# A change to a kernel

A Trainium2 kernel in Tile. Each change is traced through the code before it is run; then its result is given, and at the end why.

## The inputs

From the reference program:

~~~python
D_MODEL = 2048
BATCH = 1
SEQ = 512
DEPTH = 1
HEAD_DIM = 128
A_Q_HEADS = 8
A_KV_HEADS = 2
A_GROUP = A_Q_HEADS // A_KV_HEADS
WINDOW = 128
A_BLOCK = 128
B_HEADS = 8
GRID_W = 64
WIN_H = 8
WIN_W = 16
Q_COL_BLOCK = 16
K_COL_SPAN = Q_COL_BLOCK + WIN_W
D_FF = 5632
CONV_W = 3
ROPE_THETA = 10000.0
EPS = 1e-6
NEG = -1e30
A_Q_DIM = A_Q_HEADS * HEAD_DIM
A_KV_DIM = A_KV_HEADS * HEAD_DIM
B_DIM = B_HEADS * HEAD_DIM
IN_SPLITS = [A_Q_DIM, A_KV_DIM, A_KV_DIM, B_DIM, B_DIM, B_DIM, D_MODEL, D_MODEL]
IN_COLS = sum(IN_SPLITS)
kernel_name = "hybrid_window_gqa_natten_convglu"
_drawn_inputs = setup_inputs
def setup_inputs(seed: int = 0) -> dict:
    key = jax.random.key(seed)
    ks = jax.random.split(key, 20)
    f32 = jnp.float32
    def nrm(k, shape, scale):
        return jax.random.normal(k, shape, f32) * scale
    L = DEPTH
    return {
        "x": jax.random.normal(ks[0], (BATCH, SEQ, D_MODEL), f32),
        "norm_mix": 1.0 + nrm(ks[1], (L, D_MODEL), 0.02),
        "w_in": nrm(ks[2], (L, D_MODEL, IN_COLS), D_MODEL ** -0.5),
        "a_q_norm": 1.0 + nrm(ks[3], (L, HEAD_DIM), 0.02),
        "a_k_norm": 1.0 + nrm(ks[4], (L, HEAD_DIM), 0.02),
        "a_sink": nrm(ks[5], (L, A_Q_HEADS), 0.5),
        "b_q_norm": 1.0 + nrm(ks[6], (L, HEAD_DIM), 0.02),
        "b_k_norm": 1.0 + nrm(ks[7], (L, HEAD_DIM), 0.02),
        "b_rpb": nrm(ks[8], (L, B_HEADS, 2 * WIN_H - 1, 2 * WIN_W - 1), 0.1),
        "w_branch_a": nrm(ks[9], (L, A_Q_DIM, D_MODEL), A_Q_DIM ** -0.5),
        "w_branch_b": nrm(ks[10], (L, B_DIM, D_MODEL), B_DIM ** -0.5),
        "w_out": nrm(ks[11], (L, D_MODEL, D_MODEL), D_MODEL ** -0.5),
        "norm_ffn": 1.0 + nrm(ks[12], (L, D_MODEL), 0.02),
        "w_up": nrm(ks[13], (L, D_MODEL, 2 * D_FF), D_MODEL ** -0.5),
        "conv_w": nrm(ks[14], (L, CONV_W, 2 * D_FF), CONV_W ** -0.5),
        "conv_b": nrm(ks[15], (L, 2 * D_FF), 0.01),
        "w_down": nrm(ks[16], (L, D_FF, D_MODEL), D_FF ** -0.5),
    }
def setup_inputs(seed=0):
    import zlib
    import numpy as np
    out = dict(_drawn_inputs(seed))
    spreads = {}
    factors = {'norm_mix': 8.0,
     'a_q_norm': 8.0,
     'a_k_norm': 8.0,
     'a_sink': 8.0,
     'b_q_norm': 8.0,
     'b_k_norm': 8.0,
     'b_rpb': 6.726,
     'norm_ffn': 3.904,
     'conv_b': 7.769}
    for name, (base, spread) in spreads.items():
        noise = np.random.default_rng([zlib.crc32(name.encode()), seed]).standard_normal(out[name].shape)
        drawn = base * np.exp(spread * noise) if base else spread * noise
        out[name] = __import__('jax').numpy.asarray(drawn.astype(out[name].dtype))
    for name, factor in factors.items():
        out[name] = (out[name] * factor).astype(out[name].dtype)
    return out
~~~

## The kernel

This version passes the check below. Parts that the changes do not touch are left out, as marked.

~~~python
import math
from collections import deque
from contextlib import ExitStack
from functools import partial
import concourse.bass as bass
import concourse.tile as tile
from concourse import mybir
from concourse.masks import make_identity
from concourse._compat import with_exitstack
F32 = mybir.dt.float32
F32R = mybir.dt.float32r
AF = mybir.ActivationFunctionType
ALU = mybir.AluOpType
AX = mybir.AxisListType
PSUM = bass.MemoryType.PSUM
P = 128
D = 2048
S = 512
NT = S // P
KD = D // P
D_FF = 5632
HD = 128
EPS = 1e-6
ISQ = 1.0 / math.sqrt(HD)
KEPT = (("gffn", 16), ("conv_w", 264), ("conv_b", 88))
# ... lines 26 to 31 stand in the diff
@with_exitstack
def trunk_kernel(
    ctx: ExitStack,
    tc: tile.TileContext,
    x_t, w_in, w_branch_a, w_branch_b, w_out, w_up, w_down,
    norm_mix, small_in, bias_b,
    out,
):
# ... lines 40 to 50 stand in the diff
    banks = {
        "mm": attp("pmm", 4, space=PSUM),
        "tr": attp("ptr", N_TR, space=PSUM),
    }
    def slot(dt=F32):
        return big.tile([P, S], dt, tag="s", name="s", bufs=N_SLOTS)
    def scratch():
        return tmp["p"].tile([P, S], F32, tag="t", name="t", bufs=tmp["n"])
    def bank(tag):
        return banks[tag].tile([P, S], F32, tag=tag, name=tag)
    def dma(dst, src):
        tc.keep_in_program_order(nc.sync.dma_start(dst, src))
    def mm(o, l, r, start, stop):
        nc.tensor.matmul(o, l, r, start=start, stop=stop, skip_group_check=True)
    gmix = const.tile([P, KD], F32, tag="gmix", name="gmix")
    dma(gmix, norm_mix)
    warm = const.tile([P, 1], F32, tag="warm", name="warm")
    nc.vector.memset(warm, 0.0)
    nc.scalar.activation(warm, warm, AF.Square)
    ident = const.tile([P, P], F32, tag="ident", name="ident")
    make_identity(nc, ident)
    mhalf = const.tile([P, 16], F32, tag="mhalf", name="mhalf")
    nc.gpsimd.memset(mhalf, -0.5)
    ones = const.tile([P, P], F32, tag="ones", name="ones")
    nc.gpsimd.memset(ones, 1.0)
# ... lines 76 to 82 stand in the diff
        for name, width in names:
            part[name] = held[:, at:at + width]
            at += width
    gffn, gqb, gkb, mb = part["gffn"], part["gqb"], part["gkb"], part["mask_b"]
    gqa, gka, sink_s, ma, cb = part["gqa"], part["gka"], part["sink"], part["mask_a"], part["conv_b"]
    cw = part["conv_w"].rearrange("p (f w) -> p f w", w=3)
    cos_s = part["cos"].rearrange("p (t f) -> p t f", t=NT)
# ... lines 90 to 96 stand in the diff
    def step(layout, w, cols, acts, evac, k0=0, nk=KD, before=None, pre=None, post=None, rate=RATE):
        width = sum(n for _, n in cols)
        kpb = 1024 // width
        steps.append(partial(
            run_step, layout, kpb, width, nk, acts, evac, before, pre, post, rate))
        for k in range(0, nk, kpb):
            units.append(Plain(w, k0 + k, kpb, cols))
    class Plain:
        def __init__(self, w, k, kpb, cols):
# ... lines 106 to 112 stand in the diff
                    b = a + kpb // pieces
                    dma(
                        view[:, a:b, c0:c0 + n],
# ... lines 116 to 125 stand in the diff
                nc.vector.tensor_tensor(
                    lo[:, c:c + n], self.raw[:, c:c + n], hi[:, c:c + n].bitcast(F32),
# ... lines 128 to 144 stand in the diff
        u = units[at["use"]]
        at["use"] += 1
        return u
    def run_queued(n):
        with tc.high_priority(offset=AHEAD):
            for _ in range(min(n, len(queue))):
                queue.popleft()()
    def run_step(layout, kpb, width, nk, acts, evac, before, pre, post, rate):
        if pre:
            pre()
        outs = width // P if layout == "f" else NT
        ps = [bank("mm") for _ in range(outs)]
        for kb in range(nk // kpb):
            if before:
                before(kb)
            u = next_unit()
            hi, lo = u.hi, u.lo
            advance()
            run_queued(int((kb + 1) * rate) - int(kb * rate))
            for o in range(outs):
                for a in range(kpb):
                    k = kb * kpb + a
                    ah, al = acts[k]
                    c = slice(o * P, (o + 1) * P)
                    if layout == "f":
                        lh, ll, rh, rl = hi[:, a, c], lo[:, a, c], ah, al
                    else:
                        lh, ll, rh, rl = ah[:, c], al[:, c], hi[:, a], lo[:, a]
                    dst = ps[o] if layout == "f" else ps[o][:, :width]
                    mm(dst, lh, rh, k == 0, False)
                    mm(dst, lh, rl, False, False)
                    mm(dst, ll, rh, False, k == nk - 1)
        for o in range(outs):
            evac(o, ps[o])
        if post:
            post()
    last = {}
    def split(src, alloc=slot, g=None):
        hi, lo = alloc(F32R), alloc(F32R)
        if g is None:
            nc.scalar.copy(hi, src)
            nc.vector.tensor_tensor(lo, src, hi.bitcast(F32), ALU.subtract)
        else:
            last["act"] = nc.scalar.activation(hi, src, AF.Copy, scale=g).ins
            last["dve"] = nc.vector.scalar_tensor_tensor(
                lo, src, g, hi.bitcast(F32), op0=ALU.mult, op1=ALU.subtract).ins
        return hi, lo
    def rs_from(ss, n, count):
        nc.vector.tensor_scalar(ss, ss, 1.0 / count, EPS, op0=ALU.mult, op1=ALU.add)
        nc.gpsimd.tensor_tensor(ss, ss, mhalf[:, :n], ALU.pow)
    def square_sum(name, k, src):
        if k == 0:
            sq = sums[name] = tmp["p"].tile([P, S], F32, tag="sq", name="sq", bufs=1)
            nc.scalar.activation(sq, src, AF.Square)
        else:
            one = scratch()
            nc.scalar.activation(one, src, AF.Square)
            nc.vector.tensor_tensor(sums[name], sums[name], one, ALU.add)
    def row_factor(name):
        sq, b = sums[name], bank("tr" if "tr" in banks else "mm")
# ... lines 205 to 208 left out
        nc.vector.tensor_scalar(rs, b[:, :NT], 1.0 / D, EPS, op0=ALU.mult, op1=ALU.add)
        nc.gpsimd.tensor_tensor(rs, rs, mhalf[:, :NT], ALU.pow)
        for t in range(NT):
            dg = scratch()[:, :P]
            nc.vector.tensor_scalar(dg, ident, rs[:, t:t + 1], None, op0=ALU.mult)
            nc.tensor.matmul(b[:, t * P:(t + 1) * P], ones, dg, start=True, stop=True)
        row = const.tile([P, S], F32, tag="row", name="row")
        nc.scalar.copy(row, b)
        return rs, row
    hT, h2T, rows, sums = [], [], {}, {}
    xt, squared = [], []
    def load_xT(n):
        for k in range(len(xt), len(xt) + n):
            xt.append(slot())
            dma(xt[k], x_t[k * P:(k + 1) * P])
    def first_loads():
        load_xT(1)
        hT.append(split(xt[0], g=gmix[:, :1]))
        prep_to(0, pieces=2)
        load_xT(1)
        prep_to(1)
        load_xT(4)
    def split_hT(kb):
        done = len(hT)
        for k in range(done, READY[kb]):
            hT.append(split(xt[k], g=gmix[:, k:k + 1]))
        load_xT(min(READY[min(kb + 3, 7)] , KD) - len(xt))
        if kb == 5:
            load_smalls()
        with tc.issue_after(last["act"]), tc.issue_after(last["dve"]):
            for k in range(len(squared), done):
                squared.append(square_sum("m", k, xt[k]))
        if kb == 7:
            rows["rs"], rows["m"] = row_factor("m")
    def head_square(ps, nh, t, sums):
        raw = att.tile([P, 4, HD], F32, tag="qr", name="qr", bufs=5)
        nc.scalar.activation(raw[:, :nh], ps[:, :nh * HD].rearrange("p (h d) -> p h d", d=HD),
                             AF.Copy, scale=rows["rs"][:, t:t + 1])
        sq = scratch().rearrange("p (h d) -> p h d", d=HD)
        nc.scalar.activation(sq[:, :nh], raw[:, :nh], AF.Square)
        rs = sums[:, t, :nh]
        nc.vector.tensor_reduce(rs, sq[:, :nh], AX.X, ALU.add)
        rs_from(rs, nh, HD)
        return raw
    def head_norm(raw, nh, t, sums):
        nc.vector.tensor_tensor(
            raw[:, :nh], raw[:, :nh],
            sums[:, t, :nh].unsqueeze(2).to_broadcast([P, nh, HD]), ALU.mult)
    def rotary(raw, nh, g, t):
        nc.vector.tensor_tensor(
            raw[:, :nh], raw[:, :nh], g.unsqueeze(1).to_broadcast([P, nh, HD]), ALU.mult)
        r4 = raw.rearrange("p h (two f) -> p h two f", two=2)[:, :nh]
        a = scratch().rearrange("p (h two f) -> p h two f", two=2, f=HD // 2)[:, :nh]
        b = scratch().rearrange("p (h two f) -> p h two f", two=2, f=HD // 2)[:, :nh]
        cs = cos_s[:, t].unsqueeze(1).unsqueeze(1).to_broadcast([P, nh, 2, HD // 2])
        sn = sin_s[:, t].unsqueeze(1).unsqueeze(1).to_broadcast([P, nh, 2, HD // 2])
        nc.vector.tensor_tensor(a, r4, cs, ALU.mult)
        nc.vector.tensor_tensor(b, r4, sn, ALU.mult)
        nc.vector.tensor_tensor(r4[:, :, 0], a[:, :, 0], b[:, :, 1], ALU.subtract)
        nc.vector.tensor_tensor(r4[:, :, 1], a[:, :, 1], b[:, :, 0], ALU.add)
    def heads_T(tiles, h, g=None, grid=False):
# ... lines 270 to 274 left out
        return split(b, g=g)
    def row_heads(cols, nh, rotate, finish, on_evac=None, then=(), **kw):
        tiles, sums, res = [None] * NT, small.tile([P, NT, 4], F32, tag="rq", name="rq", bufs=3), [None] * nh
        def evac(t, ps):
            if on_evac:
                on_evac(t, ps)
            tiles[t] = head_square(ps, nh, t, sums)
        def rows_of(t):
            head_norm(tiles[t], nh, t, sums)
            if rotate is not None:
# ... lines 285 to 287 left out
        def post():
            queue.extend(partial(rows_of, t) for t in range(NT))
            queue.extend(partial(head, h) for h in range(nh))
            queue.extend(then)
        step("t", w_in, cols, hT, evac, post=post, rate=ATTENTION_RATE, **kw)
        return res
    def split_rows(vh, vl, ps, rs):
        nc.scalar.activation(vh, ps, AF.Copy, scale=rs)
        nc.vector.scalar_tensor_tensor(
            vl, ps, rs, vh.bitcast(F32), op0=ALU.mult, op1=ALU.subtract)
    def v_b(pair):
        raws, res = [], [None] * 2
        def evac(m, ps):
            v = att.tile([P, S], F32, tag="v", name="v", bufs=4)
            nc.scalar.copy(
                v.rearrange("p (j r c) -> p j r c", j=4, r=8),
                ps.rearrange("p (r j c) -> p j r c", j=4, r=8))
            raws.append(v)
        def head(h):
            v = raws[h].rearrange("p (j r c) -> p j r c", j=4, r=8)
            nc.vector.tensor_tensor(
                v, v, rows["m"].rearrange("p (r j c) -> p j r c", j=4, r=8), ALU.mult)
# ... lines 310 to 313 left out
            res[h] = split(b)
        step("f", w_in, [(C_VB + pair * 256, 256)], hT, evac,
             post=lambda: queue.extend(partial(head, h) for h in range(2)),
             rate=ATTENTION_RATE)
        return res
    def kq_b(pair, v):
# ... lines 320 to 323 left out
        res = row_heads(
            [(C_QB + pair * 256, 256), (C_KB + pair * 256, 256)], 4, None, finish,
            then=[partial(run, 0), partial(run, 1)] + [behind] * (pair == 3))
    def kv_a(**kw):
        vh, vl = [], []
        def evac_v(t, ps):
            if t % 2 == 0:
                vh.append(slot(F32R))
                vl.append(slot(F32R))
            half = slice((t % 2) * 256, (t % 2) * 256 + 256)
            split_rows(vh[-1][:, half], vl[-1][:, half], ps[:, 256:], rows["rs"][:, t:t + 1])
        k = row_heads([(C_KVA, 512)], 2, gka, heads_T, on_evac=evac_v, **kw)
        return k, (vh, vl)
    def q_a(half, k, v):
        def run(i):
            behind(attention_a(half * 4 + i, res[i], k, v))
        res = row_heads([(C_QA + half * 512, 512)], 4, gqa, heads_T,
                        then=[partial(run, i) for i in range(4)])
    pending = []
    def behind(finish=None):
        if pending:
            pending.pop()()
        if finish:
            pending.append(finish)
    def attention(dst, q, k, v_at, add_bias, sink_h=None, grid=False):
        nm = small.tile([P, 4], F32, tag="nm", name="nm")
        sm = small.tile([P, 4], F32, tag="sm", name="sm")
        pr, spans = [], []
        for j in range(4):
            k0, k1 = max(0, j - 1), min(4, j + 2)
            n = (k1 - k0) * P
            b = bank("tr")
            qh, ql = q[0][:, j * P:(j + 1) * P], q[1][:, j * P:(j + 1) * P]
            kh, kl = k[0][:, k0 * P:k1 * P], k[1][:, k0 * P:k1 * P]
            mm(b[:, :n], qh, kh, True, False)
            mm(b[:, :n], qh, kl, False, False)
            mm(b[:, :n], ql, kh, False, True)
            s = att.tile([P, 384], F32, tag="p", name="p", bufs=N_P)
            add_bias(j, k0, n, b[:, :n], s[:, :n])
            nc.vector.tensor_reduce(nm[:, j:j + 1], s[:, :n], AX.X, ALU.max, negate=True)
            pr.append(s)
            spans.append((k0, k1, n))
        if sink_h is not None:
            nc.vector.tensor_scalar(nm, nm, nsink[:, sink_h:sink_h + 1], None, op0=ALU.min)
        for j in range(4):
            n = spans[j][2]
            nc.scalar.activation(
                pr[j][:, :n], pr[j][:, :n], AF.Exp, bias=nm[:, j:j + 1], accum_out=sm[:, j:j + 1])
        if sink_h is not None:
            es = small.tile([P, 4], F32, tag="es", name="es")
            nc.scalar.activation(es, nm, AF.Exp, bias=sink_s[:, sink_h:sink_h + 1])
            nc.vector.tensor_tensor(sm, sm, es, ALU.add)
        rc = small.tile([P, 4], F32, tag="rc", name="rc")
        nc.vector.reciprocal(rc, sm)
        for j in range(4):
            n = spans[j][2]
            nc.scalar.activation(pr[j][:, :n], pr[j][:, :n], AF.Copy, scale=rc[:, j:j + 1])
        return partial(attention_out, dst, pr, spans, v_at, grid)
    def attention_out(dst, pr, spans, v_at, grid):
        acc = bank("tr")
        for kt in range(4):
# ... lines 385 to 391 left out
            ph = att.tile([P, 384], F32R, tag="ph", name="ph", bufs=2)
            pl = att.tile([P, 384], F32R, tag="pl", name="pl", bufs=2)
            nc.scalar.copy(ph[:, :n], b[:, :n])
            nc.vector.tensor_tensor(pl[:, :n], b[:, :n], ph[:, :n].bitcast(F32), ALU.subtract)
            vh, vl = v_at(kt)
            o = acc[:, j0 * P:j1 * P]
            mm(o, vh, ph[:, :n], kt == 0, False)
            mm(o, vh, pl[:, :n], False, False)
            mm(o, vl, ph[:, :n], False, kt == 3)
        res = att.tile([P, S], F32, tag="o", name="o", bufs=2)
        if grid:
            nc.scalar.copy(
                res.rearrange("p (r j c) -> p j r c", j=4, r=8),
                acc.rearrange("p (j r c) -> p j r c", j=4, r=8))
        else:
            nc.scalar.copy(res, acc)
        nc.scalar.dma_start(dst, res)
    def attention_b(h, q, k, v):
        bias = att.tile([P, 384], F32, tag="bias", name="bias", bufs=2)
        dma(bias, bias_b[:, h * 384:(h + 1) * 384])
        def add_bias(j, k0, n, ps, s):
            off = (k0 - j + 1) * P
            m0, nt = ((0, 2), (32, 3), (32, 3), (80, 2))[j]
            nc.vector.scalar_tensor_tensor(
                s, ps, ISQ, bias[:, off:off + n], op0=ALU.mult, op1=ALU.add)
            s4 = s.rearrange("p (i r c) -> p i r c", i=nt, c=16)
            msk = mb[:, m0:m0 + nt * 16].rearrange("p (i c) -> p i c", c=16)
            nc.vector.tensor_tensor(
                s4, s4, msk.unsqueeze(2).to_broadcast([P, nt, 8, 16]), ALU.add)
# ... lines 421 to 423 left out
            add_bias, grid=True)
    def attention_a(h, q, k, v):
        g = h // 4
        def add_bias(j, k0, n, ps, s):
            off = (k0 - j + 1) * P
            nc.vector.scalar_tensor_tensor(
                s, ps, ISQ, ma[:, off:off + n], op0=ALU.mult, op1=ALU.add)
        def v_at(kt):
            c = (kt % 2) * 256 + g * P
            return v[0][kt // 2][:, c:c + P], v[1][kt // 2][:, c:c + P]
        return attention(out_a[h], q, k[g], v_at, add_bias, sink_h=h)
    dram = pool("dram", 1, space=bass.MemoryType.DRAM)
    out_a = [dram.tile([P, S], F32, name=f"out_a{h}") for h in range(8)]
    out_b = [dram.tile([P, S], F32, name=f"out_b{h}") for h in range(8)]
    ka, va = kv_a(before=split_hT, pre=first_loads)
    q_a(0, ka, va)
    v = v_b(0)
    q_a(1, ka, va)
    for pair in range(4):
# ... lines 443 to 516 stand in the diff
        y = src.rearrange("p j (t n) -> p (j t) n", t=2)
        one, two = (scratch().rearrange("p (t n) -> p t n", t=2) for _ in range(2))
        t = one[:, 0], one[:, 1], two[:, 0], two[:, 1]
        nc.vector.tensor_tensor(
            one, y[:, 3::-3], y[:, 1].unsqueeze(1).to_broadcast([P, 2, 256]), ALU.subtract)
# ... lines 522 to 585 stand in the diff
    def gates(c0, base, evac, **kw):
        step("f", w_in, [(c0 + base * P, 512)], hT, lambda m, ps: evac(base + m, ps), **kw)
    def branch(w, m0, acts, evac, **kw):
        step("f", w, [(m0 * P, 512)], acts, lambda m, ps: evac(m0 + m, ps), nk=8, **kw)
    def sigmoid(m, ps, s):
        nc.vector.tensor_tensor(s, ps, rows["m"], ALU.mult)
        nc.scalar.activation(s, s, AF.Sigmoid)
    half = {}
    def slot_of(tag):
        if tag is None:
            return slot()
        if tag not in half:
            half[tag] = quad(tag)
            return half[tag][:, 0]
        return half.pop(tag)[:, 1]
    def gate_first(store):
        def evac(m, ps):
            tag = {2: "u", 3: "o"}.get(m // 4) if store is sg else None
            store[m] = slot_of(tag)
            sigmoid(m, ps, store[m])
        return evac
    def gate_after(m, ps):
        s = scratch()
        sigmoid(m, ps, s)
        nc.vector.tensor_tensor(ra[m], ra[m], s, ALU.mult)
    def evac_a(m, ps):
        if m < 8:
            nc.vector.tensor_tensor(ra[m], ps, ra[m], ALU.mult)
        else:
            ra[m] = slot_of("a" if m < 12 else None)
            nc.scalar.copy(ra[m], ps)
    def evac_b(m, ps):
        s, r = sg[m], ra[m]
        nc.vector.tensor_tensor(s, ps, s, ALU.mult)
        nc.vector.tensor_tensor(r, r, s, ALU.add)
        merged[m] = split(r)
    def split_out(dst, src):
        for o in src:
            t = scratch()
            dma(t, o)
            dst.append(split(t))
    for blk in range(2):
        gates(C_GA, blk * 4, gate_first(ra))
    def before_a():
        end_attention()
        split_out(oa, out_a)
    for blk in range(4):
        branch(w_branch_a, blk * 4, oa, evac_a, pre=before_a if blk == 0 else None)
    for blk in range(2, 4):
        gates(C_GA, blk * 4, gate_after)
    def before_b(kb):
        if kb >= 4:
            split_out(ob, out_b[2 * kb - 8:2 * kb - 6])
    for blk in range(4):
        gates(C_GB, blk * 4, gate_first(sg), before=before_b if blk == 3 else None)
# ... lines 641 to 647 stand in the diff
            m = 2 * j + i
            nc.scalar.activation(scaled[j][:, i], x2[m], AF.Copy, scale=gffn[:, m:m + 1])
    def form_pair(j):
        if j not in scaled:
            scale_pair(j)
        h2[j] = forms(scaled.pop(j))
    def project_out(n):
        def pre():
            for m in range(4 * n, 4 * n + 4):
                x2[m] = slot()
                dma(x2[m], x_t[m * P:(m + 1) * P])
        def before(kb):
            if n == 1 and kb in (2, 5):
                form_pair(0 if kb == 2 else 1)
            if n == 2 and kb == 3:
                scale_pair(2)
                scale_pair(3)
            if n == 3 and kb in (2, 4, 6, 7):
                form_pair({2: 2, 4: 3, 6: 4, 7: 5}[kb])
# ... lines 667 to 673 stand in the diff
                wst_ctx.close()
                ffn["w"] = ctx.enter_context(tc.tile_pool(name="w", bufs=2, reuse_waits="tile"))
                prep_to(at["use"] + 1)
                form_pair(6)
                form_pair(7)
        step("f", w_out, [(n * 512, 512)], merged, evac, pre=pre, before=before, post=post)
    for n in range(4):
        project_out(n)
    pairs_ff = D_FF // 256
    act = [dram.tile([P, 2, S], F32, name=f"act{j}") for j in range(pairs_ff)]
    def scale(u):
        keep(nc.vector.tensor_tensor(
            u, u, rows["f"].unsqueeze(1).to_broadcast([P, 2, S]), ALU.mult))
    def conv(u, idx):
        o, before, after = quad("o"), quad("a"), quad("a")
        for m in range(2):
            i = idx + m
            keep(nc.scalar.activation(
                o[:, m], u[:, m], AF.Identity, bias=cb[:, i:i + 1], scale=cw[:, i, 1:2]))
            keep(nc.scalar.activation(before[:, m], u[:, m], AF.Copy, scale=cw[:, i, 0:1]))
            keep(nc.scalar.activation(after[:, m], u[:, m], AF.Copy, scale=cw[:, i, 2:3]))
# ... lines 695 to 762 stand in the diff
    import numpy as np
    import concourse.bacc as bacc
    from concourse.bass_utils import run_bass_kernel_spmd
    a = {k: np.asarray(v) for k, v in inputs.items()}
    f = np.float32
    cols = lambda v: np.ascontiguousarray(v.reshape(-1, P).T)
    rep = lambda v: np.ascontiguousarray(np.broadcast_to(v.reshape(1, -1), (P, v.size)))
    half = HD // 2
    inv = (10000.0 ** (-np.arange(half) * (2.0 / HD))).astype(f)
    ang = (np.arange(S, dtype=f)[:, None] * inv[None, :]).astype(np.float64)
    tab = lambda v: np.ascontiguousarray(
        v.astype(f).reshape(NT, P, half).transpose(1, 0, 2))
    qi, ki = np.arange(P)[:, None], np.arange(384)[None, :] - P
    mask_a = np.where(np.abs(qi - ki) <= 128, 0.0, -1e30).astype(f)
    def col_mask(j, t0, t1):
        qc = 16 * j + np.arange(P)[:, None] % 16
        kc = 16 * t0 + np.arange(16 * (t1 - t0))[None, :]
        cs = np.clip(qc - 8, 0, 48)
        return np.where((kc >= cs) & (kc < cs + 16), 0.0, -1e30)
# ... lines 782 to 797 left out
    arrays = {
# ... lines 799 to 801 left out
        "w_up": a["w_up"][0], "w_down": a["w_down"][0],
        "norm_mix": cols(a["norm_mix"][0]),
        "small": np.concatenate([
# ... lines 805 to 809 left out
    args = [nc.dram_tensor(n, v.shape, mybir.dt.from_np(v.dtype), kind="ExternalInput").ap()
            for n, v in arrays.items()]
    args.append(nc.dram_tensor("out_x", (D, S), F32, kind="ExternalOutput").ap())
    with tile.TileContext(nc, schedule_with_timeline_sim=True) as tc:
        trunk_kernel(tc, *args)
    r = run_bass_kernel_spmd(nc, [arrays], core_ids=[0])
    return np.ascontiguousarray(r.results[0]["out_x"].T).reshape(1, S, D)
~~~

## The check

Each version is built for the chip and then run in the instruction-level simulator with its race detector on. The run must end, and the outputs must be finite and agree with the reference within bounds. A version can fail by a data race, a semaphore race, a deadlock, NaN or inf, wrong values, a read of memory that it has not written, or a refusal by the build. The simulator fills memory that was never written with NaN and refuses most reads of bytes that still belong to an earlier tile. Tile gives a tile its slot at its first write; tiles of one tag take their slots in the order in which the code first writes them, while other ready work may be reordered; a deadlock over slots is found when the kernel is built.

## Change 1, to the kernel above

~~~diff
--- before.py
+++ after.py
@@ -26,6 +26,7 @@
 SMALLS = (("gqb", 1), ("gkb", 1), ("sink", 8), ("gqa", 128), ("gka", 128),
           ("cos", 256), ("sin", 256), ("mask_a", 384), ("mask_b", 112))
 N_SLOTS, N_P, N_TR, AHEAD = 56, 8, 4, 400
+FILL, EDGE = 100, 24
 ATTENTION_RATE, RATE = 1.25, 3
 READY = (2, 4, 6, 9, 12, 15, 16, 16)
 C_QA, C_KVA, C_QB, C_KB, C_VB, C_GA, C_GB = 0, 1024, 1536, 2560, 3584, 4608, 6656
@@ -40,11 +41,12 @@
     nc = tc.nc
     pool = lambda name, bufs, **kw: ctx.enter_context(tc.tile_pool(name=name, bufs=bufs, **kw))
     const = pool("const", 1)
+    small = pool("small", 4)
+    fill = pool("fill", 1)
     big = pool("big", 1)
-    small = pool("small", 4)
-    pool("edge", 1, side="right").tile([P, 8], F32, tag="edge", name="edge")
+    pool("edge", 1, side="right").tile([P, EDGE], F32, tag="edge", name="edge")
     wst_ctx, att_ctx, f_ctx = ExitStack(), ExitStack(), ExitStack()
-    wst = wst_ctx.enter_context(tc.tile_pool(name="wst", bufs=3, reuse_waits="tile"))
+    wst = {"p": wst_ctx.enter_context(tc.tile_pool(name="wst", bufs=3, reuse_waits="tile"))}
     attp = lambda name, bufs, **kw: att_ctx.enter_context(tc.tile_pool(name=name, bufs=bufs, **kw))
     att = attp("att", 1, side="right")
     tmp = {"p": attp("tmp", 1, side="right"), "n": 4}
@@ -76,7 +78,8 @@
     nsink = const.tile([P, 8], F32, tag="nsink", name="nsink")
     n_kept = sum(width for _, width in KEPT)
     smalls = const.tile([P, n_kept], F32, tag="smalls", name="smalls")
-    masks = att.tile([P, small_in.shape[1] - n_kept], F32, tag="masks", name="masks")
+    fill.tile([P, FILL], F32, tag="fill", name="fill")
+    masks = att.tile([P, 1280], F32, tag="masks", name="masks")
     part = {}
     for held, names in ((smalls, KEPT), (masks, SMALLS)):
         at = 0
@@ -90,7 +93,7 @@
     sin_s = part["sin"].rearrange("p (t f) -> p t f", t=NT)
     def load_smalls():
         dma(smalls, small_in[:, :n_kept])
-        dma(masks, small_in[:, n_kept:])
+        dma(masks[:, :small_in.shape[1] - n_kept], small_in[:, n_kept:])
         nc.vector.tensor_scalar(nsink, sink_s, -1.0, None, op0=ALU.mult)
     steps, units, queue = [], [], deque()
     at = {"load": 0, "sums": 0, "prep": 0, "use": 0}
@@ -106,7 +109,7 @@
             self.w, self.k, self.kpb, self.cols = w, k, kpb, cols
         def load(self, pieces=1):
             kpb = self.kpb
-            self.raw = wst.tile([P, 1024], F32, tag="raw", name="raw", bufs=3)
+            self.raw = wst["p"].tile([P, 1024], F32, tag="raw", name="raw", bufs=3)
             view, c0 = self.raw.rearrange("p (a n) -> p a n", a=kpb), 0
             for c, n in self.cols:
                 for a in range(0, kpb, kpb // pieces):
@@ -116,10 +119,12 @@
                         self.w[(self.k + a) * P:(self.k + b) * P, c:c + n].rearrange(
                             "(a p) n -> p a n", p=P))
                 c0 += n
-        def prep(self, pieces=1):
+        def prep(self, *between, pieces=1):
             self.load(pieces)
-            hi = wst.tile([P, 1024], F32R, tag="hi", name="hi", bufs=2)
-            lo = wst.tile([P, 1024], F32R, tag="lo", name="lo", bufs=2)
+            for work in between:
+                work()
+            hi = wst["p"].tile([P, 1024], F32R, tag="hi", name="hi", bufs=2)
+            lo = wst["p"].tile([P, 1024], F32R, tag="lo", name="lo", bufs=2)
             n = 1024 // pieces
             for c in range(0, 1024, n):
                 nc.scalar.copy(hi[:, c:c + n], self.raw[:, c:c + n])
@@ -128,17 +133,20 @@
                     ALU.subtract)
             self.hi = hi.rearrange("p (a n) -> p a n", a=self.kpb)
             self.lo = lo.rearrange("p (a n) -> p a n", a=self.kpb)
-    def prep_to(n, **kw):
+    def prep_to(n, between=(), **kw):
         for u in units[at["prep"]:n + 1]:
             if isinstance(u, Product) and "w" not in ffn:
-                return
-            u.prep(**kw)
+                break
+            u.prep(*between, **kw)
+            between = ()
             at["prep"] += 1
-    def advance():
-        prep_to(at["use"] + 1)
-        for phase, d in (("sums", 2), ("load", 4 if "single" in ffn else 6)):
-            while at[phase] < len(batches) and batches[at[phase]].ready(phase, at["use"] + d):
-                getattr(batches[at[phase]], phase)()
+        for work in between:
+            work()
+    def advance(*between):
+        prep_to(at["use"] + 1, between)
+        for phase, d in (("sums", 2), ("load", 4)):
+            while at[phase] < len(products_) and products_[at[phase]].ready(phase, at["use"] + d):
+                getattr(products_[at[phase]], phase)()
                 at[phase] += 1
         make_early()
     def next_unit():
@@ -443,74 +451,59 @@
         kq_b(pair, v)
         if pair < 3:
             v = v_b(pair + 1)
-    ffn, batches, early, made = {}, [], [], []
+    ffn, products_, early, made = {}, [], deque(), deque()
     keep = tc.keep_in_program_order
-    class Twin:
-        def __init__(self, w, d, c, first, kept):
-            self.w, self.first = w[d][:, :, :, :, c:c + 256], first
-            self.kept = kept and dram.tile([P, 4, 512], F32, name=f"sums{first}")
+    class Product:
+        def __init__(self, w, first, kept):
+            self.w, self.first = w, first
+            self.kept = dram.tile([P, 4, 256], F32, name=f"sums{first}") if kept else None
+            self.made = False
         def ready(self, phase, n):
             return "f" in ffn and not early and self.first <= n
         def load(self):
-            self.x = ffn["f"].tile([P, 4, 512], F32, tag="x", name="x", bufs=3)
-            for f, (a, h) in enumerate(((0, 0), (1, 0), (1, 1), (0, 1))):
-                dma(self.x[:, f].rearrange("p (b n) -> p b n", b=2), self.w[:, :, a, h])
+            f = self.f = ffn["f"].tile([P, 7, 256], F32, tag="f", name="f", bufs=4)
+            dma(f[:, 0:2], self.w[:, :, 0])
+            dma(f[:, 2], self.w[:, 1, 1])
+            if self.made:
+                dma(f[:, 3:], self.kept)
+            else:
+                dma(f[:, 6], self.w[:, 0, 1])
         def sums(self):
-            self.s = ffn["f"].tile([P, 3, 512], F32, tag="s", name="sm", bufs=1)
-            x, s = self.x, self.s
-            keep(nc.vector.tensor_tensor(s[:, 1], x[:, 0], x[:, 3], ALU.add))
-            keep(nc.vector.tensor_tensor(x[:, 3], x[:, 3], x[:, 2], ALU.add))
-            keep(nc.vector.tensor_tensor(s[:, 0], s[:, 1], x[:, 2], ALU.add))
-            keep(nc.vector.tensor_tensor(s[:, 2], s[:, 0], x[:, 1], ALU.add))
+            if not self.made:
+                f = self.f
+                keep(nc.vector.tensor_tensor(
+                    f[:, 3:5], f[:, 2::-2], f[:, 6].unsqueeze(1).to_broadcast([P, 2, 256]),
+                    ALU.add))
+                keep(nc.vector.tensor_tensor(f[:, 5], f[:, 4], f[:, 2], ALU.add))
+                keep(nc.vector.tensor_tensor(f[:, 6], f[:, 5], f[:, 1], ALU.add))
         def store(self):
-            nc.gpsimd.dma_start(self.kept[:, 0], self.x[:, 3])
-            nc.gpsimd.dma_start(self.kept[:, 1:], self.s)
-        def part(self, b, i):
-            return (self.s if b else self.x)[:, :, i * 256:i * 256 + 256]
-    class Single:
-        def __init__(self, twin, i):
-            self.twin, self.i, self.first = twin, i, twin.first + i
-        def ready(self, phase, n):
-            return "single" in ffn and self.first <= n
-        def load(self):
-            f = self.f = ffn["f"].tile([P, 7, 256], F32, tag="f", name="f", bufs=4)
-            w = self.twin.w[:, self.i]
-            dma(f[:, 0:2], w[:, :, 0])
-            dma(f[:, 2], w[:, 1, 1])
-            if self.twin.kept is False:
-                dma(f[:, 3], w[:, 0, 1])
-            else:
-                dma(f[:, 3:], self.twin.kept[:, :, self.i * 256:self.i * 256 + 256])
-        def sums(self):
-            if self.twin.kept is False:
-                f = self.f
-                keep(nc.vector.tensor_tensor(f[:, 5], f[:, 0], f[:, 3], ALU.add))
-                keep(nc.vector.tensor_tensor(f[:, 3], f[:, 3], f[:, 2], ALU.add))
-                keep(nc.vector.tensor_tensor(f[:, 4], f[:, 5], f[:, 2], ALU.add))
-                keep(nc.vector.tensor_tensor(f[:, 6], f[:, 4], f[:, 1], ALU.add))
-        def part(self, b, i):
-            return self.f[:, 4:] if b else self.f[:, :4]
+            nc.gpsimd.dma_start(self.kept, self.f[:, 3:])
+            self.made = True
+        def prep(self, *between):
+            self.parts = []
+            for b, (tag, n) in enumerate((("a", 4), ("b", 3))):
+                if between:
+                    between[b]()
+                hi = ffn["w"].tile([P, n, 256], F32R, tag="h" + tag, name="wh", bufs=2)
+                lo = ffn["w"].tile([P, n, 256], F32R, tag="l" + tag, name="wl", bufs=2)
+                f = self.f[:, 4 * b:4 * b + n]
+                keep(nc.scalar.copy(hi, f))
+                keep(nc.vector.tensor_tensor(lo, f, hi.bitcast(F32), ALU.subtract))
+                self.parts += [(hi[:, i], lo[:, i]) for i in range(n)]
+            for work in between[2:]:
+                work()
     def make_early():
         if "f" not in ffn or not early:
             return
-        move = ("load", "sums", "store")[len(made)]
-        getattr(early[0], move)()
-        made.append(move)
-        if move == "store":
-            made.clear()
-            early.pop(0)
-    class Product:
-        def __init__(self, batch, i):
-            self.batch, self.i = batch, i
-        def prep(self):
-            self.parts = []
-            for b, (tag, n) in enumerate((("a", 4), ("b", 3))):
-                hi = ffn["w"].tile([P, n, 256], F32R, tag="h" + tag, name="wh", bufs=2)
-                lo = ffn["w"].tile([P, n, 256], F32R, tag="l" + tag, name="wl", bufs=2)
-                f = self.batch.part(b, self.i)
-                keep(nc.scalar.copy(hi, f))
-                keep(nc.vector.tensor_tensor(lo, f, hi.bitcast(F32), ALU.subtract))
-                self.parts += [(hi[:, i], lo[:, i]) for i in range(n)]
+        made.append(0)
+        if len(made) % 5 == 0:
+            return
+        n = len(made) - len(made) // 5 - 1
+        for move, i in (("store", n - 2), ("sums", n - 1), ("load", n)):
+            if 0 <= i < len(early):
+                getattr(early[i], move)()
+        if n - 2 == len(early) - 1:
+            early.clear()
     def quad(tag):
         return ffn["q"].tile([P, 2, S], F32, tag=tag, name=tag, bufs=2)
     def forms(src):
@@ -522,64 +515,67 @@
         nc.vector.tensor_tensor(t[2], t[0], y[:, 0], ALU.add)
         nc.vector.tensor_tensor(t[3], t[2], y[:, 2], ALU.subtract)
         res = []
-        for v in (y[:, 0], y[:, 2], t[3], t[1], t[2], t[0], y[:, 3]):
+        for v in (y[:, 0], y[:, 2], t[3], t[1], t[0], t[2], y[:, 3]):
             o = slot(F32R)
             nc.scalar.copy(o[:, :256], v)
             nc.vector.tensor_tensor(o[:, 256:], v, o[:, :256].bitcast(F32), ALU.subtract)
             res.append(o)
         return res
-    def products(w, c, pairs, acts, evac, before=None, single=False, kept=()):
+    def products(w, c, acts, evac, before=None, kept=()):
         def run():
             ps = []
-            for i, j in enumerate(pairs):
+            for i in range(8):
                 if before:
                     before(i)
                 u = next_unit()
                 for f, (wh, wl) in enumerate(u.parts):
                     if i == 0:
                         ps.append(bank("mm"))
-                    a = acts[j][f]
+                    a = acts[i][f]
                     for m in range(2):
                         o, s = ps[f][:, m * 256:(m + 1) * 256], slice(m * P, (m + 1) * P)
                         mm(o, wh[:, s], a[:, :256], i == m == 0, False)
                         mm(o, wh[:, s], a[:, 256:], False, False)
-                        mm(o, wl[:, s], a[:, :256], False, i == len(pairs) - 1 and m == 1)
-                if i == len(pairs) - 1:
-                    combine(ps, evac)
-                advance()
+                        mm(o, wl[:, s], a[:, :256], False, i == 7 and m == 1)
+                advance(*(combine(ps, evac) if i == 7 else ()))
                 run_queued(1)
-            if before:
-                before(len(pairs))
         steps.append(run)
-        v = w.rearrange("(d b a p) (h n) -> d p b a h n", b=2, a=2, p=P, h=2)
-        for j in pairs[::2]:
-            t = Twin(v, j // 2, c, len(units), j // 2 in kept)
-            held = [Single(t, 0), Single(t, 1)] if single else [t, t]
-            batches.extend(held if single else held[:1])
-            units.extend(Product(b, i) for i, b in enumerate(held))
-            if j // 2 in kept:
-                early.append(t)
+        v = w.rearrange("(d b p) (h n) -> d p b h n", b=2, p=P, h=2)
+        for i in range(8):
+            u = Product(v[i, :, :, :, c:c + 256], len(units), i in kept)
+            units.append(u)
+            products_.append(u)
+            if i in kept:
+                early.append(u)
     def combine(ps, evac):
-        q1, q2, q4, q5, q6, q7, q3 = [p.rearrange("p (m n) -> p m n", m=2) for p in ps]
+        q1, q2, q4, q5, q7, q6, q3 = [p.rearrange("p (m n) -> p m n", m=2) for p in ps]
         v = lambda: scratch().rearrange("p (m n) -> p m n", m=2)
         top, low, p1, v2 = quad("u"), quad("u"), v(), v()
         left, right = slice(0, 256), slice(256, 512)
-        keep(nc.scalar.copy(p1, q1))
-        keep(nc.vector.tensor_tensor(top[:, :, left], q2, p1, ALU.add))
-        keep(nc.vector.tensor_tensor(v2, p1, q6, ALU.subtract))
-        keep(nc.vector.tensor_tensor(p1, v2, q5, ALU.add))
-        keep(nc.vector.scalar_tensor_tensor(v2, q7, -1.0, v2, op0=ALU.mult, op1=ALU.subtract))
-        keep(nc.vector.tensor_tensor(low[:, :, right], v2, q5, ALU.subtract))
-        keep(nc.vector.tensor_tensor(low[:, :, left], v2, q4, ALU.subtract))
-        keep(nc.vector.tensor_tensor(top[:, :, right], q3, p1, ALU.add))
-        evac(top, low)
+        add = lambda *args: keep(nc.vector.tensor_tensor(*args))
+        def one():
+            keep(nc.scalar.copy(p1, q1))
+            add(top[:, :, left], q2, p1, ALU.add)
+            keep(nc.scalar.copy(low[:, :, left], q4))
+            keep(nc.scalar.copy(low[:, :, right], q5))
+        def two():
+            add(v2, p1, q6, ALU.subtract)
+            add(p1, v2, low[:, :, right], ALU.add)
+            keep(nc.vector.scalar_tensor_tensor(
+                v2, q7, -1.0, v2, op0=ALU.mult, op1=ALU.subtract))
+            add(top[:, :, right], q3, p1, ALU.add)
+        def three():
+            both = low.rearrange("p m (t n) -> p m t n", t=2)
+            add(both, v2.unsqueeze(2).to_broadcast([P, 2, 2, 256]), both, ALU.subtract)
+            evac(top, low)
+        return one, two, three
     def end_attention():
         run_queued(len(queue))
         behind()
         att_ctx.close()
         ffn["q"] = pool("q", 2, side="right")
         tmp["p"], tmp["n"] = pool("tmp2", 1, side="right"), 3
-        ffn["f"] = f_ctx.enter_context(tc.tile_pool(name="f", bufs=3, side="right"))
+        ffn["f"] = f_ctx.enter_context(tc.tile_pool(name="f", bufs=4, side="right"))
         banks.clear()
         banks["mm"] = pool("pmm2", 8, space=PSUM)
     ra, sg, merged, oa, ob = {}, {}, [None] * KD, [], []
@@ -641,7 +637,7 @@
     for blk in range(4):
         branch(w_branch_b, blk * 4, ob, evac_b)
     x2, h2, scaled = [None] * KD, {}, {}
-    total = [[dram.tile([P, 2, S], F32, name=f"total{h}{s}") for s in range(4)] for h in range(2)]
+    total = [dram.tile([P, 2, S], F32, name=f"total{j}") for j in range(KD // 2)]
     def scale_pair(j):
         scaled[j] = quad("a")
         for i in range(2):
@@ -667,7 +663,7 @@
         def evac(o, ps):
             m = 4 * n + o
             nc.vector.tensor_tensor(x2[m], ps, x2[m], ALU.add)
-            nc.gpsimd.dma_start(total[m // 8][m % 8 // 2][:, m % 2], x2[m])
+            nc.gpsimd.dma_start(total[m // 2][:, m % 2], x2[m])
             square_sum("f", m, x2[m])
         def post():
             if n == 3:
@@ -695,68 +691,69 @@
         nc.gpsimd.dma_start(o[:, :, 1:], before[:, :, :S - 1], accum_op=ALU.add)
         nc.gpsimd.dma_start(o[:, :, :S - 1], after[:, :, 1:], accum_op=ALU.add)
         return o
+    parts = [range(pairs_ff // 2), range(pairs_ff // 2, pairs_ff)]
+    acts = [[], []]
+    pending_act = [lambda: None]
     def up(s):
         def evac(gate, val):
             held = {}
+            def silu():
+                keep(nc.scalar.activation(held["g"], held["g"], AF.Silu))
             def out_part():
                 g, v = held["g"], held["v"]
-                keep(nc.scalar.activation(g, g, AF.Silu))
                 keep(nc.vector.tensor_tensor(v, g, v, ALU.mult))
                 nc.gpsimd.dma_start(act[s], v)
             wait = lambda: None
             queue.extend((
-                partial(scale, gate), lambda: held.update(g=conv(gate, 2 * s)),
-                wait, partial(scale, val), lambda: held.update(v=conv(val, 44 + 2 * s)),
-                wait, wait, out_part))
+                wait, partial(scale, gate), pending_act.pop(),
+                lambda: held.update(g=conv(gate, 2 * s)), wait, partial(scale, val), silu,
+                lambda: held.update(v=conv(val, 44 + 2 * s))))
+            pending_act.append(out_part)
         def before(i):
             if s == 0 and i == 5:
                 rows["f"] = row_factor("f")[1]
             if s == pairs_ff - 1 and i >= 1:
-                form_down(0, i - 1)
+                split_act(0, i - 1)
             if s == pairs_ff - 1 and i == 6:
                 f_ctx.close()
-                ffn["f"] = ctx.enter_context(
-                    tc.tile_pool(name="f2", bufs=4, side="right", reuse_waits="tile"))
-                ffn["single"] = True
-                advance()
-        products(w_up, s * 256, range(8), h2, evac, before=before)
-    def down(part, pairs, nxt=()):
-        last = not nxt
-        skip = len(pairs) - len(nxt)
-        for s in range(4):
-            old = []
-            def evac(top, low, s=s, old=old):
-                for h, t in enumerate((top, low)):
-                    if not last:
-                        nc.gpsimd.dma_start(total[h][s], t, accum_op=ALU.add)
-                    else:
-                        nc.vector.tensor_tensor(t, t, old[h], ALU.add)
-                        m = 8 * h + 2 * s
-                        nc.scalar.dma_start(
-                            out[m * P:(m + 2) * P].rearrange("(m p) n -> p m n", p=P), t)
-            def before(i, s=s, old=old):
-                if last and i == len(pairs) - 2:
-                    for h in range(2):
-                        old.append(quad("a"))
-                        dma(old[h], total[h][s])
-                if s == 3:
-                    for n in FORM[part][i]:
-                        form_down(part + 1, n)
-            products(w_down, s * 256, pairs, down_forms[part], evac, before=before,
-                     single=True, kept=[d for d in range(11) if d % 3 != 2])
-    down_forms = {0: {}, 1: {}, 2: {}}
-    def form_down(part, j):
-        a = quad("a")
-        dma(a, act[j])
-        down_forms[part][j] = forms(a)
-    FORM = {0: [()] + [(8 + i,) for i in range(8)],
-            1: [()] + [(16 + i,) for i in range(6)] + [(), ()],
-            2: [()] * 9}
+                wst["p"] = ctx.enter_context(
+                    tc.tile_pool(name="wst2", bufs=3, side="right", reuse_waits="tile"))
+        products(w_up, s * 256, h2, evac, before=before,
+                 kept=range(8) if s in (0, pairs_ff - 1) else (2, 3, 7))
+    def split_act(part, n):
+        if n < len(parts[part]):
+            a = quad("a")
+            dma(a, act[parts[part][n]])
+            acts[part] += [split(a[:, i]) for i in range(2)]
+    def down(part, n):
+        held = []
+        def before(kb):
+            if part == n == 0:
+                if kb + 7 < len(parts[0]):
+                    split_act(0, kb + 7)
+                if kb == 9:
+                    queue.append(pending_act.pop())
+            if part == 0 and n == 3:
+                split_act(1, kb)
+            if kb == 8:
+                for j in range(2):
+                    held.append(quad("u"))
+                    dma(held[j], total[2 * n + j])
+        def evac(o, ps):
+            m, x = 4 * n + o, held[o // 2]
+            nc.vector.tensor_tensor(x[:, o % 2], ps, x[:, o % 2], ALU.add)
+            if part == 0:
+                if o % 2:
+                    nc.gpsimd.dma_start(total[m // 2], x)
+            else:
+                nc.scalar.dma_start(out[m * P:(m + 1) * P], x[:, o % 2])
+        step("f", w_down, [(n * 512, 512)], acts[part], evac, k0=2 * parts[part][0],
+             nk=2 * len(parts[part]), before=before, rate=1)
     for s in range(pairs_ff):
         up(s)
-    down(0, range(0, 8), range(8, 16))
-    down(1, range(8, 16), range(16, 22))
-    down(2, range(16, 22))
+    for part in range(2):
+        for n in range(4):
+            down(part, n)
     for st in steps:
         st()
 def kernel(**inputs):
~~~

### Trace

1. The diff, hunk by hunk:
- Constants `FILL, EDGE` are added.
- Pools: `fill` is new (400 B), `small` moves, `edge` grows from 32 to 96 B, and `wst` becomes a dict.
- `masks` becomes a fixed 1280 columns, with its DMA cut to match.
- `prep`, `prep_to` and `advance` take `between` work.
- `Twin`, `Single` and `Product` merge into one `Product` with tile "f" [P,7,256], bufs 4.
- `make_early` becomes a three-deep pipeline.
- `sums`, `forms` and `combine` reorder two of the seven products; `combine` returns three closures.
- `total` is nine-to-five relabelled as 8 tiles by tile pair.
- `up` gets a new queue order with a delayed `out_part`.
- `down` becomes a plain `step("f", ...)` in two K parts, using pool `wst2`.

Correction on `total`: it was 2×4 tiles and is now `KD // 2` = 8.

2. Masks and fill. The SMALLS widths sum to 1+1+8+128+128+256+256+384+112 = 1274. `masks[:, :small_in.shape[1] - n_kept]` takes 1274 of 1280, and no named part reaches the last 6 columns, so unwritten bytes are not read. `fill` is never written or read, like `edge`.

3. Space in bytes per partition.
- FFN phase before: big 56·2048 = 114688, w 28672, q 24576, tmp2 8192, f 3·8192+6144 = 30720.
- After: f is 4·7168 = 28672, which is 2048 less, against 416+64 more for fill (400 padded to a multiple of 32) and edge. The FFN peak falls.
- Attention phase: big 114688, wst 28672, tmp 10240, att about 49152 with the printed tags, 202752 in all. That is below the former FFN sum of 206848 by about 4 KiB, so 480 more fits under what already fitted. Att tiles in left-out lines, if any, cannot be counted.
- `wst2`: raw 3·4096 + hi 2·4096 + lo 2·4096 = 28672, exactly the closed f pool.

4. Weight sums. `v` has rows d·256+b·128+p, so f0=W11, f1=W21, f2=W22, f6=W12.
- `f[:, 2::-2]` gives planes 2 and 0: f3=W22+W12, f4=W11+W12.
- Then f5=f4+W22, and f6=f5+W21. W12 is overwritten only after its last read.
- The old order was s0=W11+W12+W22, s1=W11+W12, s2. The new one places W11+W12 at position 4 and the triple at 5.
- `forms` swaps to `t[0], t[2]`, and `combine` unpacks `q7, q6`. All three swaps agree. The negative step has disjoint input and output planes.

5. Does `combine` still compute the same?
- q4 and q5 are copied to low left and right.
- v2=p1−q6; p1=v2+q5; v2=−q7−v2; top right=q3+p1.
- `three` forms v2−q4 and v2−q5 through the `t` axis, in place on identical addresses.
- Each vector instruction has at most one PSUM tensor, as the Trainium skill's PSUM page requires. The values are unchanged.

6. Are all early sums stored before the first product load? Kept products: 8+20·3+8 = 76. Clearing needs n=77, so len−len//5=78, that is len=97. Advances after `end_attention`: 16+16+32+16+32 = 112. Fifteen remain, and `ready` holds loads back while `early` is non-empty.
- First trips: len 1 loads 0; len 2 sums 0, loads 1; len 3 stores 0, sums 1, loads 2.
- Len 5 is skipped; len 4 and 6 give n=3 and 4, so no n is lost.
- `made=True` precedes every later `load`, which then reads the stored four planes; the DRAM tile carries the dependency.

7. Load, sums, prep near the boundary, with F the first product. At use=F−3 loads reach F+1; at F−2 sums takes F; at F−1 sums takes F+1; at use=F load asks for F+4. That is a fifth f tile with four slots, so it waits for F's prep, traced afterwards in `post`. Can this cycle? The sync queue holds F+4's load as its last entry there; prep F needs its earlier load, its sums and pool `w`, which waits on wst matmuls already fed, and `keep` ties its copies only to scalar and vector work traced before them, none of which needs F+4's load. No cycle. Steady state: after unit i, prep i+2, sums i+3, load i+5, whose slot was i+1's, already prepped.

8. Product hi/lo, bufs 2: prep of i+2 is traced after the matmuls of i, so the kept copies wait backwards only. At i=7, `one` and `two` release banks before the a and b copies, `three` runs after and reads no bank; those copies need the slots of the unit just multiplied, not banks of the next group. Eight banks against seven per group leaves one for `row_factor("f")`.

9. Queue for s: eight entries, one popped after i=7 and seven during i=0..6 of s+1. The `u` quads are thus consumed before the next `combine` at i=7. `pending_act.pop()` runs the previous `out_part` before the new `conv` claims an "o" quad, so two "o" buffers suffice. `silu` comes after `held["g"]` is set.

10. Last up step, s=21. `before(6)` closes f when use stands at unit 174 of 176; the advance at i=5 has prepped 175, so no product still needs f. At i=6 unit 176 (Plain) preps from `wst2`, whose reuse waits cover f's readers. At i=7 unit 177 loads, runs the three closures, then splits.

11. Are activations present? `split_act(0, 0..6)` runs at i=1..7, then 7..10 at kb=0..3 of the first down step; kb uses pair kb. Act 21: its `conv` entries end at kb=6, `out_part` is appended at kb=9 and run in that same trip, and act 21 is read in n=3 at kb=10. Nothing reads an unwritten act tile.

12. Slots: h2 holds 8·7 = 56, all of them. At i=1 h2[0] frees 7 and the split takes 4; through i=7, 28 of 49. Part 0 ends with 44. In n=3, 12 are free, and each kb takes 4 and gives back 4. "a" quads: splits interleave with `conv`, each waiting only on an earlier split or accumulate DMA. The u tiles at kb=8 follow the last `conv` at kb=6.

13. Down indices: k0 = 0 and 22, nk = 22, kpb = 2, 11 trips, so kb==8 is reached. act[s][:, i] is row tile 2s+i, matching `(self.k + a) * P`. total[2n+j] matches m//2. Part 0 adds and writes back; part 1 reads it through the tracked DRAM tile and writes `out` by m. Every m is covered once. Unit 178's hi is traced before unit 176's matmuls, but that copy is not kept in order, so it can be scheduled after them.

14. Weighing: no fault found. The riskiest new access is `wst2` over the closed f pool, closed by `reuse_waits="tile"` together with unit 175's prep at i=5. Next is the F+4 load, closed by the empty sync queue behind it. Residual risk lies in slot ordering the builder decides. The forecast is a pass.

Verdict before the run: it passes the check (chance of passing: 88 in 100).

### Result

The version passed the check.

## Why change 1 passed

A near version deadlocked:

~~~text
DeadlockException: Deadlock detected!
Tile u_21104 (needed by I-21105, InstDMACopy from kernel.py::64) is waiting for a slot of tag 'u' (without tag= or offset=, a tile's tag is its name) of pool 'q' (bufs=2); all of that tag's slots are held by u_20844, u_21102.
If the tiles on a line above must be live at the same time, raise bufs= for their tag or give some of them another tag.
  line 810, in kernel: with tile.TileContext(nc, schedule_with_timeline_sim=True) as tc:
~~~

From that version to this one:

~~~diff
--- before.py
+++ after.py
@@ -736,5 +736,5 @@
             if part == 0 and n == 3:
                 split_act(1, kb)
-            if kb == 6:
+            if kb == 8:
                 for j in range(2):
                     held.append(quad("u"))
~~~

The place that could most easily have broken is the first `down` step, where `held.append(quad("u"))` takes both "u" slots, which the last `up` step's `top` and `low` hold until the entries in `queue` have read them.

The code decides it. The last `evac` queues eight entries. One is popped after i=7, the other seven at `rate=1` in kb=0 to 6. `conv(gate, ...)` therefore comes at kb=2, and `conv(val, ...)`, the last reader of `low`, at kb=6. `run_step` calls `before(kb)` ahead of `run_queued`, so at kb=6 the two loads are traced before that reader. `if kb == 8:` puts them two trips after it, when both old tiles have had all their readers.

The near version differs only in `if kb == 6:`. Its message names an `InstDMACopy` waiting for u_21104, with the slots held by u_20844 and u_21102. Likely u_21102 is `held[0]`, in the slot `top` gave up, and u_20844 is `low`, still unread by `conv`.

The message does not name what kept that `conv` from going first. Trace order alone does not explain it, since the fifth f load of step 7 also precedes its slot's readers and passes. That last link stays open.

The trace in hindsight. Step 12 decided it: "The u tiles at kb=8 follow the last `conv` at kb=6". Steps 9 and 11 supply the count, eight entries with the eighth popped at kb=6, and it recounts correctly. 

Step 14 ranks `wst2` and the F+4 load as riskiest and does not name the "u" order, the place where the near version fell. Step 3 could not count tiles in left-out lines, and step 13 left the order of unit 178's copy to the scheduler. The pass settles for this build that the space suffices and that the f, `wst2` and "u" slots close without a cycle. It settles nothing about the chip.

To carry over. When a step takes both slots of a two-buffer tag whose earlier tiles are read from a delayed work queue, count the pops per trip and check that the new first writes are traced after the last queued reader, including whether `before` runs ahead of the pop in the same trip.
